# A change to a kernel

A Trainium2 kernel in Tile for eight cores. Each change is traced through the code before it is run; then its result is given, and at the end why.

## The inputs

From the reference program:

~~~python
D_MODEL = 2048
BATCH = 1
SEQ = 256
DEPTH = 1
HEAD_DIM = 128
N_HEADS_DIL = 8
N_HEADS_FOX = 8
D_DIL = N_HEADS_DIL * HEAD_DIM
D_FOX = N_HEADS_FOX * HEAD_DIM
DIL_PATTERNS = ((128, 1), (512, 4), (2048, 16))
MAX_WINDOW = 2048
Q_BLOCK = 128
ROPE_THETA = 500000.0
ROPE_DIM = HEAD_DIM // 4
D_FF = 5632
NORM_EPS = 1e-6
IN_SPLITS = (D_DIL, D_DIL, D_DIL, D_FOX, D_FOX, D_FOX, N_HEADS_FOX, D_MODEL, D_MODEL)
IN_COLS = sum(IN_SPLITS)
kernel_name = "hybrid_dilated_fox_gated_macaron"
_drawn_inputs = setup_float32
def setup_float32(seed: int = 0) -> dict:
    key = jax.random.key(0)
    ks = jax.random.split(key, 20)
    f32 = jnp.float32
    def w(k, shape, fan_in):
        return jax.random.normal(k, shape, f32) * fan_in ** -0.5
    def gain(k):
        return 1.0 + 0.02 * jax.random.normal(k, (DEPTH, D_MODEL), f32)
    return {
        "x": jax.random.normal(ks[0], (BATCH, SEQ, D_MODEL), f32),
        "ffn1_norm": gain(ks[1]),
        "ffn1_w_gate": w(ks[2], (DEPTH, D_MODEL, D_FF), D_MODEL),
        "ffn1_w_up": w(ks[3], (DEPTH, D_MODEL, D_FF), D_MODEL),
        "ffn1_w_down": w(ks[4], (DEPTH, D_FF, D_MODEL), D_FF),
        "mix_norm": gain(ks[5]),
        "w_in": w(ks[6], (DEPTH, D_MODEL, IN_COLS), D_MODEL),
        "b_forget": 4.0 + jax.random.normal(ks[7], (DEPTH, N_HEADS_FOX), f32),
        "b_gate_dil": 0.02 * jax.random.normal(ks[8], (DEPTH, D_MODEL), f32),
        "b_gate_fox": 0.02 * jax.random.normal(ks[9], (DEPTH, D_MODEL), f32),
        "w_proj_dil": w(ks[10], (DEPTH, D_DIL, D_MODEL), D_DIL),
        "w_proj_fox": w(ks[11], (DEPTH, D_FOX, D_MODEL), D_FOX),
        "w_out": w(ks[12], (DEPTH, D_MODEL, D_MODEL), D_MODEL),
        "ffn2_norm": gain(ks[13]),
        "ffn2_w_gate": w(ks[14], (DEPTH, D_MODEL, D_FF), D_MODEL),
        "ffn2_w_up": w(ks[15], (DEPTH, D_MODEL, D_FF), D_MODEL),
        "ffn2_w_down": w(ks[16], (DEPTH, D_FF, D_MODEL), D_FF),
        "final_norm": 1.0 + 0.02 * jax.random.normal(ks[17], (D_MODEL,), f32),
    }
def setup_float32(seed=0):
    import zlib
    import numpy as np
    out = dict(_drawn_inputs(seed))
    spreads = {}
    factors = {'ffn1_norm': 6.193,
     'mix_norm': 8.0,
     'b_gate_dil': 49.476,
     'b_gate_fox': 47.422,
     'ffn2_norm': 7.144,
     'final_norm': 7.996}
    for name, (base, spread) in spreads.items():
        noise = np.random.default_rng([zlib.crc32(name.encode()), seed]).standard_normal(out[name].shape)
        drawn = base * np.exp(spread * noise) if base else spread * noise
        out[name] = __import__('jax').numpy.asarray(drawn.astype(out[name].dtype))
    for name, factor in factors.items():
        out[name] = (out[name] * factor).astype(out[name].dtype)
    return out
def setup_inputs():
    return {k: jnp.asarray(v).astype(jnp.bfloat16) for k, v in setup_float32(0).items()}
~~~

## The kernel

This version passes the check below. Parts that the changes do not touch are left out, as marked.

~~~python
import contextlib
import numpy as np
import ml_dtypes
from concourse import mybir
import concourse.bass as bass
AX = ("core_a", "core_b", "hbm")
ACTF = mybir.ActivationFunctionType
ALU = mybir.AluOpType
ENG = mybir.EngineType
D = 2048
EPS = 1e-6
def input_shard_spec():
    col3 = (None, None, AX)
    return {
        "ffn1_w_gate": col3, "ffn1_w_up": col3, "ffn1_w_down": (None, AX, None),
        "ffn2_w_gate": col3, "ffn2_w_up": col3, "ffn2_w_down": (None, AX, None),
        "w_proj_dil": col3, "w_proj_fox": col3, "w_out": col3,
        "mix_norm": (None, AX), "ffn2_norm": (None, AX),
        "b_gate_dil": (None, AX), "b_gate_fox": (None, AX),
    }
def _tables():
    pos = np.arange(256, dtype=np.float32)
# ... lines 23 to 25 left out
    rope = np.zeros((2, 2, 32, 256), np.float32)
# ... lines 27 to 30 left out
    rope[1, 0] = 1.0
# ... lines 32 to 45 left out
    for ty in range(2):
# ... lines 47 to 49 left out
    ident = np.eye(128, dtype=np.float32)
    u = np.triu(np.ones((128, 128), np.float32))
    u0 = np.concatenate([u, np.ones((128, 128), np.float32)], axis=1)
    shift = np.zeros((128, 240), np.float32)
    same = np.zeros((128, 128), np.float32)
    for i in range(128):
        shift[i, 112 + i % 16] = 1.0
        same[i, i % 16::16] = 1.0
    cb = np.concatenate([rot, u0, shift, same], axis=1)
    sel = np.zeros((8, 128, 4), np.float32)
    for c in range(8):
        sel[c, 0::16, 0] = 1.0
        sel[c, 1 + 2 * (c % 4)::16, 1] = 1.0
        sel[c, 2 + 2 * (c % 4)::16, 2] = 1.0
    return rope, tab, cb.astype(ml_dtypes.bfloat16), ident.astype(ml_dtypes.bfloat16), sel
def kernel(tc, ins, outs):
    nc = tc.nc
    bf, f16, f32 = mybir.dt.bfloat16, mybir.dt.float16, mybir.dt.float32
    rope_n, tab_n, cb_n, id_n, sel_n = _tables()
    rope_d = nc.inline_tensor(rope_n)
# ... lines 70 to 73 left out
    BC = [(b, c) for b in range(2) for c in range(2)]
    SH = 1.0 / 64.0
    with contextlib.ExitStack() as st:
# ... lines 77 to 79 left out
        def psum(dt=f32):
            return pp.tile([128, 512 if dt == f32 else 1024], dt, name="b", tag="b")
        def T(shape, dt, name, **k):
            return pool.tile(shape, dt, name=name, **k)
        def W(shape, dt, name, **k):
            return work.tile(shape, dt, name=name, **{"tag": name, **k})
        ra = {bc: T([128, 8, 128], bf, "ra%d%d" % bc) for bc in BC}
        rx_t = T([128, 4, 8, 128], bf, "rx_t")
        rx = {(b, c): rx_t[:, 2 * b + c] for b, c in BC}
        fin = [rx_t[:, 2 * b:2 * b + 2].rearrange("p a r f -> p (a r f)") for b in range(2)]
        xr = [T([128, 256], f32, f"xr{b}") for b in range(2)]
        ry = {bc: T([128, 8, 128], bf, "ry%d%d" % bc) for bc in BC}
# ... lines 92 to 94 left out
        free_sems = list(cc.sems)
        def exchange(dst, src, **pat):
            sem = free_sems.pop()
            inc = cc.remote_dma_broadcast_einops(dst, src, remote_sem=sem, **pat)
            cc.wait_inc(sem, inc, acquire=[dst])
        def a2a(dst, src):
            exchange(dst, src, rearrange="R p S f -> S p R f")
        def ag(dst, src):
            exchange(dst, src, repeat="R p f -> S p R f")
        st.enter_context(tc.manual_schedule())
        mm = nc.tensor.matmul
        act = nc.scalar.activation
        stt = nc.vector.scalar_tensor_tensor
# ... lines 108 to 110 left out
        mhalf = T([128, 2], f32, "mhalf")
# ... lines 112 to 123 left out
        hT = {"ffn1": h_t[:].bitcast(f16), "ffn2": h_t[:]}
        queue = []
        sync_dep = mybir.DependencyInfo(mybir.DependencyClass.Sync, mybir.DependencyReason.DATA)
        def wdma(out, in_, limit=1 << 20):
            d = nc.sync.dma_start(out=out, in_=in_)
            n = 2
            for e in out.shape:
                n *= e
            if limit:
                tot = n
                for p, pn_ in reversed(queue):
                    tot += pn_
                    if tot > limit:
                        tc.add_manual_dep(d.ins, p.ins.name, sync_dep, reason="bounded queue")
                        break
            queue.append((d, n))
        x_t = T([128, 2, D], bf, "x_t", tag="wg0")
        xsrc = ins["x"][0].rearrange("(b p) d -> p b d", p=128)
        def load_x(q):
            wdma(x_t[:, :, q * 512:(q + 1) * 512], xsrc[:, :, q * 512:(q + 1) * 512], limit=0)
        def gu_tile(pfx):
            return T([128, 16, 1408], bf, pfx + "gu", tag="gu")
        def load_gu(t, pfx, lo, hi):
            for nm, a, b, at in (("gate", 0, 448, 0), ("up", 0, 384, 1024), ("up", 384, 704, 448), ("gate", 448, 704, 768)):
                wdma(t[:, lo:hi, at:at + b - a], ins[f"{pfx}_w_{nm}"][0].rearrange("(k p) f -> p k f", p=128)[:, lo:hi, a:b], limit=(5 << 18) if pfx == "ffn2" else (3 << 20) if lo else 0)
        def gcol(i):
            return i * 128 if i < 3 else 768 + (i - 3) * 128
        def ucol(i):
            return 1024 + i * 128 if i < 3 else 512 + (i - 3) * 128
        def wd_tile(pfx):
            t = T([128, 5, D], bf, pfx + "wd", tag="wd")
            return t, [t[:, k, :] for k in range(5)] + [wdt[:]]
        def load_wd(t, pfx, lo, hi, limit=5 << 18):
            src = ins[pfx + "_w_down"][0]
            wdma(t[:, 0:3, lo:hi], src[0:384, lo:hi].rearrange("(k p) f -> p k f", p=128), limit)
            wdma(t[:, 3:5, lo:hi], src[448:704, lo:hi].rearrange("(k p) f -> p k f", p=128), limit)
            wdma(wdt[0:64, lo:hi], src[384:448, lo:hi], limit)
        load_x(0)
        ident = T([128, 128], bf, "ident")
        nc.scalar.dma_start(out=ident[:], in_=id_d[:])
        ga1 = T([16, 128], bf, "ga1")
        nc.scalar.dma_start(out=ga1[:], in_=ins["ffn1_norm"][0].rearrange("(a b) -> a b", b=128))
        gu1 = gu_tile("ffn1")
        for q in range(8):
            load_gu(gu1, "ffn1", 2 * q, 2 * q + 2)
            if q < 3:
                load_x(q + 1)
        wd1, wd1k = wd_tile("ffn1")
        load_wd(wd1, "ffn1", 0, 1024, 3 << 20)
        load_wd(wd1, "ffn1", 1024, 2048, 3 << 20)
        cbt = T([128, 752], bf, "cbt")
        nc.sync.dma_start(out=cbt[:], in_=cb_d[:])
        rotm, u0, shift, same = cbt[:, 0:128], cbt[:, 128:384], cbt[:, 384:624], cbt[:, 624:752]
        pid = nc.sync.partition_id()
        ty = pid // 4
        hp = pid % 4
        xo_t = T([128, 2, 256], bf, "xo_t")
        nc.sync.dma_start(out=xo_t[:], in_=ins["x"][0, :, bass.ds(pid * 256, 256)].rearrange("(b p) d -> p b d", p=128))
        w_in = ins["w_in"][0]
        nc.sync.dma_start(out=l_wf[:, :, 1:9], in_=w_in[bass.ds(pid * 256, 256), 6144:6152].rearrange("(c p) f -> p c f", p=128))
        wqkv = []
        for j in range(3):
            t = T([128, 16, 256], bf, f"wqkv{j}", tag=f"wqkv{j}")
            for hf in range(4):
                wdma(t[:, hf * 4:(hf + 1) * 4, :],
                     w_in[hf * 512:(hf + 1) * 512, bass.ds(ty * 3072 + hp * 256 + j * 1024, 256)].rearrange("(k p) f -> p k f", p=128), 3 << 18)
            wqkv.append(t)
            if j == 0:
                sel_t = T([128, 4], f32, "sel_t")
                nc.sync.dma_start(out=sel_t[:], in_=sel_d[bass.ds(pid, 1), :, :].rearrange("o p t -> p (o t)"))
            if j == 1:
                rope_t = T([32, 2, 256], f32, "rope_t")
                nc.sync.dma_start(out=rope_t[:], in_=rope_d[bass.ds(ty, 1), :, :, :].rearrange("o c p t -> p (o c) t"))
                tab_t = T([128, 385], f32, "tab_t")
                nc.sync.dma_start(out=tab_t[:], in_=tab_d[bass.ds(ty, 1), :, :].rearrange("o p t -> p (o t)"))
                bfb = T([128, 2], bf, "bfb")
                nc.sync.dma_start(out=bfb[:], in_=ins["b_forget"][:, bass.ds(hp * 2, 2)].to_broadcast([128, 2]))
        def bc(ap, n):
            return ap.rearrange("p (o t) -> p o t", o=1).to_broadcast([ap.shape[0], n, ap.shape[1]])
        xT = T([128, 16, 256], f16, "xT", tag="wg1")
        junk = T([128, D], bf, "junk", tag="snd0")
        ssq = T([128, 2, 4], f32, "ssq")
        dg = T([128, 2, 128], f16, "dg")
        g1c = T([128, 16], f32, "g1c")
        gt = T([128, 8], f32, "gt")
        hb = T([128, 4], f32, "hb")
        est = T([128, 2], f32, "est")
        rt = T([128, 2], f32, "rt")
        identf = T([128, 128], f32, "identf")
        def x_sq(q):
            v = [x_t[:, b, q * 512:(q + 1) * 512] for b in range(2)]
            act(junk[:, 0:512], v[1], ACTF.Square, accum_out=ssq[:, 1, q:q + 1])
            nc.vector.tensor_tensor_reduce(junk[:, 512:1024], v[0], v[0], 1.0, 0.0, ALU.mult, ALU.add, ssq[:, 0, q:q + 1])
        def x_trans(q):
            for half in range(2):
                tp = psum()
                k0 = 4 * q + 2 * half
                for kk in range(2):
                    for b in range(2):
                        mm(tp[:, (kk * 2 + b) * 128:(kk * 2 + b + 1) * 128], x_t[:, b, (k0 + kk) * 128:(k0 + kk + 1) * 128], dg[:, b, :], start=True, stop=True)
                if half:
                    for kk in range(2):
                        act(xT[:, k0 + kk, :], tp[:, kk * 256:(kk + 1) * 256], ACTF.Copy, scale=g1c[:, k0 + kk:k0 + kk + 1])
                else:
                    nc.vector.tensor_tensor(xT[:, k0:k0 + 2, :], tp[:].rearrange("p (k t) -> p k t", k=2),
                                            g1c[:, k0:k0 + 2].rearrange("p (k o) -> p k o", o=1).to_broadcast([128, 2, 256]), ALU.mult)
        gps = psum(bf)
        nc.tensor.transpose(gps[:, 0:16], ga1[:], ident[0:16, 0:16])
        x_sq(0)
        nc.vector.tensor_scalar(est[:], ssq[:, :, 0], 1.0 / 512, EPS, ALU.mult, ALU.add)
        nc.gpsimd.tensor_tensor(est[:], est[:], mhalf[:], ALU.pow)
        nc.vector.tensor_copy(g1c[:], gps[:, 0:16])
        for b in range(2):
            nc.vector.tensor_scalar(dg[:, b, :], ident[:], est[:, b:b + 1], None, ALU.mult)
        x_trans(0)
        ga2 = T([8, 128], bf, "ga2")
        for i, nm in enumerate(("mix_norm", "ffn2_norm", "b_gate_dil", "b_gate_fox")):
            nc.gpsimd.dma_start(out=ga2[2 * i:2 * i + 2, :], in_=ins[nm][0].rearrange("(a b) -> a b", b=128))
        def rstat_full():
            nc.vector.tensor_reduce(rt[:], ssq[:], mybir.AxisListType.X, ALU.add)
            nc.vector.tensor_scalar(rt[:], rt[:], 1.0 / D, EPS, ALU.mult, ALU.add)
            nc.gpsimd.tensor_tensor(rt[:], rt[:], mhalf[:], ALU.pow)
            nc.gpsimd.tensor_copy(identf[:], ident[:])
            e16 = T([128, 2], f16, "e16")
            nc.vector.tensor_copy(e16[:], est[:])
            rr = T([128, 2, 2], f32, "rr")
            nc.vector.tensor_copy(rr[:, 0, :], e16[:])
            nc.vector.reciprocal(rr[:, 0, :], rr[:, 0, :])
            nc.vector.tensor_tensor(rr[:, 0, :], rr[:, 0, :], rt[:], ALU.mult)
            nc.vector.tensor_scalar(rr[:, 1, :], rt[:], 1.0, SH, ALU.min, ALU.mult)
            imt = T([128, 2], f32, "imt")
            nc.vector.reciprocal(imt[:], rr[:, 1, :])
            dgf = W([128, 4, 128], f32, "dgf", tag="big", bufs=3)
            for i in range(4):
                nc.vector.tensor_scalar(dgf[:, i, :], identf[:], rr[:, i // 2, i % 2:i % 2 + 1], None, ALU.mult)
            return dgf, imt
        def rstat_bc(dgf):
            rp = psum()
            mm(rp[:], one_f[:], dgf[:].rearrange("p b t -> p (b t)"), start=True, stop=True)
            rb_ = T([128, 512], f32, "rrb_rmb")
            nc.vector.tensor_copy(rb_[:], rp[:])
            return rb_[:, 0:256], rb_[:, 256:512]
# ... lines 266 to 272 left out
        def glu1_out(h, zu, s):
            stt(h, zu[:, 1, :], SH, s[:], ALU.mult, ALU.mult)
        def glu1_mixed(bank):
            zu = W([64, 2, 256], f32, "zu1", tag="big", bufs=3)
            nc.vector.tensor_tensor(zu[:, 0, :], bank[0:64, 0:256], rrb[0:64, :], ALU.mult)
            nc.vector.tensor_tensor(zu[:, 1, :], bank[64:128, 0:256], rrb[64:128, :], ALU.mult)
            s = W([64, 256], f32, "sl")
            act(s[:], zu[:, 0, :], ACTF.Silu)
            return hT["ffn1"][0:64, 5, :], zu, s
        def view(ap, dt):
            return ap if dt == bf else ap.bitcast(dt)
        KD = (0, 1, 2, 5, 3, 4)
        snds = {}
        def down1(b, c, g):
            if g == 0 and c == 0:
                snds[b] = T([128, 2, 8, 128], f16, f"snd{b}", tag=f"snd{b}")
            ps = psum()
            for ri in range(4):
                m = (g * 4 + ri) * 2 + c
                for k in KD:
                    mm(ps[:, ri * 128:(ri + 1) * 128], wd1k[k][:, m * 128:(m + 1) * 128], hT["ffn1"][:, k, b * 128:(b + 1) * 128], start=(k == 0), stop=(k == 4))
            o = snds[b][:, c, g * 4:g * 4 + 4, :].rearrange("p a f -> p (a f)")
            if g:
                nc.vector.tensor_copy(o, ps[:])
                a2a(view(ra[b, c][:], f16), snds[b][:, c])
            else:
                act(o, ps[:], ACTF.Copy)
        def reduce_x(src, mul, xin, xout):
            rs = W([128, 128], f32, "rs")
            nc.vector.tensor_reduce(rs[:], src.rearrange("p s f -> p f s"), mybir.AxisListType.X, ALU.add)
            stt(xout, rs[:], mul, xin, ALU.mult, ALU.add)
        sqs = {}
        def square(xs, b, c):
            if c == 0:
                sqs[b] = W([128, 2, 128], bf, "sq")
            act(sqs[b][:, c, :], xs, ACTF.Square)
        def stats(b, stage, xg=None):
            ps = psum()
            for c in range(2):
                mm(ps[:, 0:128], l_one[:], sqs[b][:, c, :], start=(c == 0), stop=(c == 1 and xg is None))
            if xg is not None:
                for c in range(2):
                    mm(ps[:, 0:128], l_wf[:, c, :], xg[b, c][:], start=False, stop=(c == 1))
            ss = W([16, 128], f32, "ss")
            nc.vector.tensor_copy(ss[:], ps[0:16, 0:128])
            exchange(st_r[stage][b][:], ss[:], repeat="R p f -> S (R p) f")
        def rtok(stage, b, name, inv=None):
            ps = psum()
            mm(ps[:, 0:4], st_r[stage][b][:], sel_t[:], start=True, stop=True)
            t = W([128, 1], f32, "rtv")
            nc.vector.tensor_scalar(t[:], ps[:, 0:1], 1.0 / D, EPS, ALU.mult, ALU.add)
            r = T([128, 1], f32, name)
            nc.gpsimd.tensor_tensor(r[:], t[:], mhalf[:, 0:1], ALU.pow)
            if inv is not None:
                nc.vector.tensor_tensor(r[:], r[:], inv, ALU.mult)
            return r, ps
        def rdiag(rt_):
            dgr = W([128, 128], f32, "dgr")
            nc.vector.tensor_scalar(dgr[:], identf[:], rt_[:], None, ALU.mult)
            return dgr
        def rbc(dgr, name):
            ps = psum()
            mm(ps[:, 0:128], one_f[:], dgr[:], start=True, stop=True)
            r = T([128, 128], f32, name)
            nc.vector.tensor_copy(r[:], ps[:, 0:128])
            return r
        banks = [psum() for _ in range(5)]
        mb = psum()
        def gu1_mixed(ks):
            for k in ks:
                mm(mb[:, 0:256], gu1[:, k, 384:512], xT[:, k, :], start=(k == 0), stop=(k == 15))
        def gu1_pair(i, ks):
            for j, col in enumerate((gcol(i), ucol(i))):
                for k in ks:
                    mm(banks[i][:, j * 256:(j + 1) * 256], gu1[:, k, col:col + 128], xT[:, k, :],
                       start=(k == 0 and j == 0), stop=(k == 15), skip_group_check=True)
        def gu1_all(ks):
            gu1_mixed(ks)
            for i in range(5):
                gu1_pair(i, ks)
# ... lines 353 to 372 left out
        act(warm[:], warm[:], ACTF.Exp)
        xres = T([128, 2, 2, 128], f32, "xres", tag="xres_x2")
        tp = psum(bf)
        for b in range(2):
            for c in range(2):
                nc.tensor.transpose(tp[:, (b * 2 + c) * 128:(b * 2 + c + 1) * 128], xo_t[:, b, c * 128:(c + 1) * 128], ident[:])
        nc.vector.tensor_copy(xres[:].rearrange("p b c t -> p (b c t)"), tp[:, 0:512])
        x1 = T([128, 2, 2, 128], f32, "x1")
        xg = {}
        def x1_piece(b, c):
            reduce_x(view(ra[b, c][:], f16), 0.5 / SH, xres[:, b, c, :], x1[:, b, c, :])
            xg[b, c] = T([128, 128], f16, "xg%d%d" % (b, c), tag="xg%d%d" % (b, c))
            stt(xg[b, c][:], x1[:, b, c, :], gt[:, c:c + 1], rmb[:, b * 128:(b + 1) * 128], ALU.mult, ALU.mult)
            ag(view(rx[b, c], f16), xg[b, c][:])
            square(x1[:, b, c, :], b, c)
        down1(0, 0, 0)
        down1(0, 1, 0)
        down1(0, 0, 1)
        down1(0, 1, 1)
        down1(1, 0, 0)
        x1_piece(0, 0)
        down1(1, 0, 1)
        x1_piece(0, 1)
        down1(1, 1, 0)
        down1(1, 1, 1)
        stats(0, 0, xg)
        x1_piece(1, 0)
        wg = []
        for j in range(2):
            t = T([128, 16, 256], bf, f"wg{j}", tag=f"wg{j}")
            for hf in range(4):
                wdma(t[:, hf * 4:(hf + 1) * 4, :],
                     w_in[hf * 512:(hf + 1) * 512, bass.ds(pid * 256 + 6152 + j * 2048, 256)].rearrange("(k p) f -> p k f", p=128), 3 << 18)
            wg.append(t)
        wp = []
        for j, nm in enumerate(("w_proj_dil", "w_proj_fox")):
            t = T([128, 8, 256], bf, f"wp{j}", tag=f"snd{j}")
            wdma(t[:], ins[nm][0].rearrange("(k p) f -> p k f", p=128))
            wp.append(t)
        gu2 = gu_tile("ffn2")
        for q in range(4):
            load_gu(gu2, "ffn2", 4 * q, 4 * q + 4)
        x1_piece(1, 1)
        def chunks(t, b, dt=bf):
            return [view(t[b, c][:], dt)[:, R, :] for c in range(2) for R in range(8)]
        KO = [2 * R + c for c in range(2) for R in range(8)]
        qk = T([128, 4, 256], f16, "qk")
        v = T([128, 2, 256], bf, "v")
        scale = 128 ** -0.5
        lu = [T([128, 2, 128 * (2 - b)], f32, f"lu{b}") for b in range(2)]
        mc = [T([128, 2, 128 * (b + 1)], f32, f"mc{b}") for b in range(2)]
        rb, rtk, fl, psq = {}, {}, {}, {}
        def qk_mm(b, js):
            xc = chunks(rx, b, f16)
            if b not in psq:
                psq[b] = psum()
            for j in js:
                for k in range(16):
                    mm(psq[b][:, j * 128:(j + 1) * 128], wqkv[j // 2][:, KO[k], (j % 2) * 128:(j % 2 + 1) * 128], xc[k], start=(k == 0), stop=(k == 15))
        def r_mm(b):
            rtk[b], fl[b] = rtok(0, b, f"rmk{b}", imt[:, b:b + 1])
        def r_bc(b):
            rb[b] = rbc(rdiag(rtk[b]), f"rm{b}")
        z = T([128, 2, 2], f32, "fz")
        az = T([128, 2, 2], f32, "faz")
        def forget_a():
            for b in range(2):
                stt(z[:, b, :], fl[b][:, 1:3], rtk[b][:], bfb[:], ALU.mult, ALU.add)
            stt(az[:], z[:], -1.0, z[:], ALU.mult, ALU.max)
            act(az[:], az[:], ACTF.Exp, scale=-1.0)
            act(az[:], az[:], ACTF.Ln, bias=1.0)
        def forget_b():
            nc.vector.tensor_scalar(z[:], z[:], 0.0, None, ALU.min)
            nc.vector.tensor_tensor(z[:], az[:], z[:], ALU.subtract)
            nc.vector.tensor_scalar(z[:], z[:], tab_t[:, 0:1], None, ALU.mult)
            for b in range(2):
                for h in range(2):
                    nc.vector.tensor_scalar(lu[b][:, h, :], u0[:, 0:128 * (2 - b)], z[:, b, h:h + 1], None, ALU.mult)
        def qk_evac(b):
            tok = slice(b * 128, (b + 1) * 128)
            stt(qk[:, 0:2, tok], psq[b][:, 0:256].rearrange("p (a t) -> p a t", t=128), scale, bc(rb[b][:], 2), ALU.mult, ALU.mult)
            nc.vector.tensor_tensor(qk[:, 2:4, tok], psq[b][:, 256:512].rearrange("p (a t) -> p a t", t=128), bc(rb[b][:], 2), ALU.mult)
        def v_mm(b):
            xc = chunks(rx, b, f16)
            psv = psum()
            for k in range(16):
                mm(psv[:, 0:256], xc[k], wqkv[2][:, KO[k], :], start=(k == 0), stop=(k == 15))
            act(v[:, b, :], psv[:, 0:256], ACTF.Copy, scale=rtk[b][:])
        def rope(b):
            tok = slice(b * 128, (b + 1) * 128)
            psr = psum()
            mm(psr[:], rotm, qk[:, :, tok], start=True, stop=True)
            tq = W([32, 4, 128], f32, "tq", tag="big", bufs=3)
            nc.gpsimd.tensor_tensor(tq[:], qk[0:32, :, tok], bc(rope_t[:, 0, tok], 4), ALU.mult)
            tr = W([32, 4, 128], f32, "tr", tag="big", bufs=3)
            nc.vector.tensor_tensor(tr[:], psr[0:32, :].rearrange("p (a t) -> p a t", t=128), bc(rope_t[:, 1, tok], 4), ALU.mult)
            nc.vector.tensor_tensor(qk[0:32, :, tok], tq[:], tr[:], ALU.add)
        def bias():
            psc = psum()
            for h in range(2):
                mm(psc[:, h * 256 + 128:(h + 1) * 256], one_f[:], lu[0][:, h, 128:256], start=True, stop=False)
                mm(psc[:, h * 256 + 128:(h + 1) * 256], one_f[:], lu[1][:, h, :], start=False, stop=True)
                mm(psc[:, h * 256:h * 256 + 128], one_f[:], lu[0][:, h, 0:128], start=True, stop=True)
            pv = psc[:].rearrange("p (h t) -> p h t", h=2)
            for b in range(2):
                w = 128 * (b + 1)
                nc.vector.tensor_tensor(mc[b][:], pv[:, :, 0:w], bc(tab_t[:, 1 + 128 * b:1 + 128 * b + w], 2), ALU.add)
        pn = {}
        smx = {}
        def scores(b):
            w = 128 * (b + 1)
            ps = psum()
            for h in range(2):
                mm(ps[:, h * w:(h + 1) * w], qk[:, h, b * 128:(b + 1) * 128], qk[:, 2 + h, 0:w], start=True, stop=True)
            smx[b] = []
            for h in range(2):
                sc = W([128, w], f32, "sc%d" % b)
                nm = W([128, 1], f32, "nm")
                nc.vector.tensor_tensor_reduce(sc[:], ps[:, h * w:(h + 1) * w], mc[b][:, h, :], -1.0, 3.0e38, ALU.add, ALU.min, nm[:])
                den = W([128, 1], f32, "den%d" % b)
                act(sc[:], sc[:], ACTF.Exp, bias=nm[:], scale=-1.0, accum_out=den[:])
                smx[b].append((sc, den))
        def softmax(b):
            for h in range(2):
                sc, den = smx[b][h]
                rd = W([128, 1], f32, "rd")
                nc.vector.reciprocal(rd[:], den[:])
                pb = W([128, 128 * (b + 1)], bf, f"pb{b}")
                nc.vector.tensor_scalar(pb[:], sc[:], rd[:], None, ALU.mult)
                pn[b, h] = pb
        pts = {}
        def att_t(b):
            w = 128 * (b + 1)
            pst = psum(bf)
            for h in range(2):
                for kb in range(b + 1):
                    nc.tensor.transpose(pst[:, h * w + kb * 128:h * w + (kb + 1) * 128], pn[b, h][:, kb * 128:(kb + 1) * 128], ident[:])
            pts[b] = W([128, 512], bf, "pt")
            nc.vector.tensor_copy(pts[b][:, 0:w], pst[:, 0:w])
            act(pts[b][:, w:2 * w], pst[:, w:2 * w], ACTF.Copy)
        def att_v(b):
            w = 128 * (b + 1)
            psy = psum()
            for h in range(2):
                for kb in range(b + 1):
                    mm(psy[:, h * 128:(h + 1) * 128], v[:, kb, h * 128:(h + 1) * 128], pts[b][:, h * w + kb * 128:h * w + (kb + 1) * 128], start=(kb == 0), stop=(kb == b))
            for h in range(2):
                ys = T([128, 128], bf, "ys%d%d" % (b, h))
                if h:
                    act(ys[:], psy[:, 128:256], ACTF.Copy)
                else:
                    nc.vector.tensor_copy(ys[:], psy[:, 0:128])
                ag(ry[b, h][:], ys[:])
        th = [T([128, 4, 128], f16, f"th{b}") for b in range(2)]
        psg = {}
        def gates(b, j):
            if j == 0:
                psg[b] = psum()
            xc = chunks(rx, b, f16)
            for k in range(16):
                mm(psg[b][:, j * 128:(j + 1) * 128], wg[j // 2][:, KO[k], (j % 2) * 128:(j % 2 + 1) * 128], xc[k], start=(k == 0), stop=(k == 15))
        def gates_fin(b):
            gz = W([128, 4, 128], f32, "gz", tag="big", bufs=3)
            nc.vector.tensor_tensor(gz[:], psg[b][:].rearrange("p (a t) -> p a t", t=128), bc(rb[b][:], 4), ALU.mult)
            for j in range(4):
                act(th[b][:, j, :], gz[:, j, :], ACTF.Tanh, bias=hb[:, j:j + 1], scale=0.5)
        def proj(b):
            ps = psum()
            t = W([128, 4, 128], f32, "mt", tag="big", bufs=3)
            for c in range(2):
                for br in range(2):
                    o = (c * 2 + br) * 128
                    for h in range(2):
                        for R in range(4):
                            mm(ps[:, o:o + 128], wp[br][:, 2 * R + h, c * 128:(c + 1) * 128], ry[b, h][:, 4 * br + R, :], start=(h == 0 and R == 0), stop=(h == 1 and R == 3))
                stt(t[:, 2 * c:2 * c + 2, :], th[b][:].rearrange("p (r c) t -> p c r t", c=2)[:, c], 1.0,
                    ps[:, c * 256:(c + 1) * 256].rearrange("p (r t) -> p r t", r=2), ALU.add, ALU.mult)
                ms = T([128, 128], bf, "ms%d%d" % (b, c))
                nc.vector.tensor_tensor(ms[:], t[:, 2 * c, :], t[:, 2 * c + 1, :], ALU.add)
                ag(ra[b, c][:], ms[:])
        def wout(b):
            mcx = chunks(ra, b)
            for c in range(2):
                ps = psum()
                for k in range(16):
                    mm(ps[:, 0:128], wo[:, KO[k], c * 128:(c + 1) * 128], mcx[k], start=(k == 0), stop=(k == 15))
                stt(x2[:, b, c, :], ps[:, 0:128], 0.5, x1[:, b, c, :], ALU.mult, ALU.add)
                t = T([128, 128], bf, "xh%d%d" % (b, c), tag="xg%d%d" % (b, c))
                act(t[:], x2[:, b, c, :], ACTF.Copy, scale=gt[:, 2 + c:3 + c])
                ag(rx[b, c], t[:])
                square(x2[:, b, c, :], b, c)
        def x2_tokens(b):
            ps = psum()
            for c in range(2):
                mm(ps[:, c * 128:(c + 1) * 128], x2[:, b, c, :], identf[:], start=True, stop=True)
            t = W([128, 256], f32, "x2s", tag="sl")
            nc.vector.tensor_copy(t[:], ps[:, 0:256])
            exchange(xr[b][:], t[:], rearrange="R (S p) f -> S (R p) f")
        qk_mm(0, range(2))
        r_mm(0)
        qk_mm(0, range(2, 4))
        r_bc(0)
        qk_evac(0)
        v_mm(0)
        stats(1, 0, xg)
        rope(0)
        qk_mm(1, range(2))
        r_mm(1)
        r_bc(1)
        forget_a()
        qk_mm(1, range(2, 4))
        qk_evac(1)
        v_mm(1)
        wo = T([128, 16, 256], bf, "wo", tag="wqkv2")
        for hf in range(2):
            wdma(wo[:, hf * 8:(hf + 1) * 8, :], ins["w_out"][0, hf * 1024:(hf + 1) * 1024, :].rearrange("(k p) f -> p k f", p=128))
        rope(1)
        forget_b()
        gates(0, 0)
        bias()
        scores(0)
        scores(1)
        softmax(0)
        gates(0, 1)
        gates(0, 2)
        softmax(1)
        att_t(0)
        gates(0, 3)
        att_v(0)
        gates_fin(0)
        gates(1, 0)
        att_t(1)
        gates(1, 1)
        att_v(1)
        gates(1, 2)
        proj(0)
        gates(1, 3)
        gates_fin(1)
        proj(1)
        x2 = T([128, 2, 2, 128], f32, "x2", tag="xres_x2")
        wd2, wd2k = wd_tile("ffn2")
        load_wd(wd2, "ffn2", 0, 1024)
        load_wd(wd2, "ffn2", 1024, 2048)
        act(warm[:], warm[:], ACTF.Silu)
        wout(0)
        wout(1)
        r2 = {}
        def glu2(bank, i, r, b, pairs):
            zu = W([128, 2 * pairs, 128], bf, "zu")
            nc.vector.tensor_tensor(zu[:], bank[:, 0:256 * pairs].rearrange("p (a t) -> p a t", t=128), bc(r, 2 * pairs), ALU.mult)
            zv = zu[:].rearrange("p (a g) t -> p a g t", g=2)
            s = W([128, pairs, 128], bf, "s2")
            act(s[:], zv[:, :, 0, :], ACTF.Silu)
            nc.vector.tensor_tensor(hT["ffn2"][:, i:i + pairs, b * 128:(b + 1) * 128], zv[:, :, 1, :], s[:], ALU.mult)
        def glu2_mixed(bank, r, b):
# ... lines 628 to 632 left out
            nc.vector.tensor_tensor(hT["ffn2"][0:64, 5, b * 128:(b + 1) * 128], z[:, 1, :], s[:], ALU.mult)
        def gu2_pair(ps, i, a, b, cs=(0, 1)):
            xc = chunks(rx, b)
            for j, col in enumerate((gcol(i), ucol(i))):
                o = (a * 2 + j) * 128
                for k in range(16):
                    mm(ps[:, o:o + 128], gu2[:, KO[k], col:col + 128], xc[k], start=(k == 0), stop=(k == 15))
        def gu2_mixed(b):
            xc = chunks(rx, b)
            ps = psum()
            for k in range(16):
                mm(ps[:, 0:128], gu2[:, KO[k], 384:512], xc[k], start=(k == 0), stop=(k == 15))
            return ps
        gfin = T([128, 256], bf, "gfin")
        for j in range(8):
            nc.sync.dma_start(out=gfin[16 * j:16 * j + 16, :], in_=ins["final_norm"][j * 256:(j + 1) * 256].rearrange("(o f) -> o f", o=1).to_broadcast([16, 256]))
        p0 = psum()
        gu2_pair(p0, 0, 0, 0)
        stats(0, 1)
        gu2_pair(p0, 1, 1, 0)
        pm = gu2_mixed(0)
        r2k0, _ = rtok(1, 0, "r2k0")
        d0 = rdiag(r2k0)
        stats(1, 1)
        p1 = psum()
        gu2_pair(p1, 2, 0, 0)
        r2[0] = rbc(d0, "r20")
        glu2(p0, 0, r2[0][:], 0, 2)
        gu2_pair(p1, 3, 1, 0)
        r2k1, _ = rtok(1, 1, "r2k1")
        d1 = rdiag(r2k1)
# ... lines 664 to 671 left out
        pm = gu2_mixed(1)
        glu2_mixed(pm, r2[1][:], 1)
        for i in (0, 2):
            ps = psum()
            gu2_pair(ps, i, 0, 1)
            gu2_pair(ps, i + 1, 1, 1)
            glu2(ps, i, r2[1][:], 1, 2)
        ps = psum()
        gu2_pair(ps, 4, 0, 1)
        glu2(ps, 4, r2[1][:], 1, 1)
        samef = T([128, 128], f32, "samef")
        nc.gpsimd.tensor_copy(samef[:], same)
        def down2(b, half):
            if half == 0:
                snds[b] = T([128, D], bf, f"sndb{b}", tag=f"snd{b}")
            for dq in (2 * half, 2 * half + 1):
                ps = psum()
                for k in KD:
                    mm(ps[:], hT["ffn2"][:, k, b * 128:(b + 1) * 128], wd2k[k][:, dq * 512:(dq + 1) * 512], start=(k == 0), stop=(k == 4))
                o = snds[b][:, dq * 512:(dq + 1) * 512]
                if dq % 2:
                    nc.vector.tensor_copy(o, ps[:])
                else:
                    act(o, ps[:], ACTF.Copy)
            exchange(ry[b, half][:].rearrange("p a f -> p (a f)"), snds[b][:, half * 1024:(half + 1) * 1024], rearrange="R (S p) f -> S (R p) f")
        red = {}
        def reduce_tok(b, half):
            if half == 0:
                red[b] = psum()
            src = ry[b, half][:].rearrange("p a f -> p (a f)")
            for j in range(4 * half, 4 * half + 4):
                mm(red[b][:, 0:256], shift[:, 112 - 16 * j:240 - 16 * j], src[:, (j % 4) * 256:(j % 4 + 1) * 256], start=(j == 0), stop=(j == 7))
        def finish(b):
            x3 = W([128, 256], f32, "x3", tag="sc")
            stt(x3[:], red[b][:, 0:256], 0.5, xr[b][:], ALU.mult, ALU.add)
            jk = W([128, 256], f32, "x3sq", tag="sl")
            sq = T([128, 1], f32, f"sq3{b}")
            act(jk[:], x3[:], ACTF.Square, accum_out=sq[:])
            ps = psum()
            mm(ps[:, 0:1], samef[:], sq[:], start=True, stop=True)
            r = T([128, 1], f32, f"r3{b}")
            nc.vector.tensor_tensor(x3[:], x3[:], gfin[:], ALU.mult)
            nc.vector.tensor_scalar(r[:], ps[:, 0:1], 1.0 / D, EPS, ALU.mult, ALU.add)
            nc.gpsimd.tensor_tensor(r[:], r[:], mhalf[:, 0:1], ALU.pow)
            o = T([128, 256], bf, f"o{b}")
            nc.vector.tensor_scalar(o[:], x3[:], r[:], None, ALU.mult)
            exchange(fin[b].rearrange("p (j f) -> p j f", j=8), o[:], repeat="R (j p) f -> S (R p) j f", sizes={"j": 8})
            nc.sync.dma_start(out=outs[0][0, b * 128:(b + 1) * 128, :], in_=fin[b])
        down2(0, 0)
        down2(0, 1)
        down2(1, 0)
        reduce_tok(0, 0)
        reduce_tok(0, 1)
        down2(1, 1)
        finish(0)
        reduce_tok(1, 0)
        reduce_tok(1, 1)
        finish(1)
~~~

## The check

Each version is built for the chip and then run in the instruction-level simulator with its race detector on. The run must end, and the outputs must be finite and agree with the reference within bounds. A version can fail by a data race, a semaphore race, a deadlock, NaN or inf, wrong values, a read of memory that it has not written, or a refusal by the build. The simulator fills memory that was never written with NaN and refuses most reads of bytes that still belong to an earlier tile. Tile gives a tile its slot at its first write; tiles of one tag take their slots in the order in which the code first writes them, while other ready work may be reordered; a deadlock over slots is found when the kernel is built.

## Change 1, to the kernel above

~~~diff
--- before.py
+++ after.py
@@ -58,7 +58,7 @@
     cb = np.concatenate([rot, u0, shift, same], axis=1)
     sel = np.zeros((8, 128, 4), np.float32)
     for c in range(8):
-        sel[c, 0::16, 0] = 1.0
+        sel[c, 0::16, 0] = 1.0 / D
         sel[c, 1 + 2 * (c % 4)::16, 1] = 1.0
         sel[c, 2 + 2 * (c % 4)::16, 2] = 1.0
     return rope, tab, cb.astype(ml_dtypes.bfloat16), ident.astype(ml_dtypes.bfloat16), sel
@@ -143,9 +143,11 @@
             wdma(x_t[:, :, q * 512:(q + 1) * 512], xsrc[:, :, q * 512:(q + 1) * 512], limit=0)
         def gu_tile(pfx):
             return T([128, 16, 1408], bf, pfx + "gu", tag="gu")
-        def load_gu(t, pfx, lo, hi):
-            for nm, a, b, at in (("gate", 0, 448, 0), ("up", 0, 384, 1024), ("up", 384, 704, 448), ("gate", 448, 704, 768)):
-                wdma(t[:, lo:hi, at:at + b - a], ins[f"{pfx}_w_{nm}"][0].rearrange("(k p) f -> p k f", p=128)[:, lo:hi, a:b], limit=(5 << 18) if pfx == "ffn2" else (3 << 20) if lo else 0)
+        def load_gu(t, pfx, lo, hi, parts=range(4), limit=3 << 20):
+            cols = (("gate", 0, 448, 0), ("up", 0, 384, 1024), ("up", 384, 704, 448), ("gate", 448, 704, 768))
+            for i in parts:
+                nm, a, b, at = cols[i]
+                wdma(t[:, lo:hi, at:at + b - a], ins[f"{pfx}_w_{nm}"][0].rearrange("(k p) f -> p k f", p=128)[:, lo:hi, a:b], limit)
         def gcol(i):
             return i * 128 if i < 3 else 768 + (i - 3) * 128
         def ucol(i):
@@ -165,7 +167,7 @@
         nc.scalar.dma_start(out=ga1[:], in_=ins["ffn1_norm"][0].rearrange("(a b) -> a b", b=128))
         gu1 = gu_tile("ffn1")
         for q in range(8):
-            load_gu(gu1, "ffn1", 2 * q, 2 * q + 2)
+            load_gu(gu1, "ffn1", 2 * q, 2 * q + 2, limit=(3 << 20) if q else 0)
             if q < 3:
                 load_x(q + 1)
         wd1, wd1k = wd_tile("ffn1")
@@ -186,7 +188,7 @@
             t = T([128, 16, 256], bf, f"wqkv{j}", tag=f"wqkv{j}")
             for hf in range(4):
                 wdma(t[:, hf * 4:(hf + 1) * 4, :],
-                     w_in[hf * 512:(hf + 1) * 512, bass.ds(ty * 3072 + hp * 256 + j * 1024, 256)].rearrange("(k p) f -> p k f", p=128), 3 << 18)
+                     w_in[hf * 512:(hf + 1) * 512, bass.ds(ty * 3072 + hp * 256 + j * 1024, 256)].rearrange("(k p) f -> p k f", p=128), 1 << 19)
             wqkv.append(t)
             if j == 0:
                 sel_t = T([128, 4], f32, "sel_t")
@@ -210,10 +212,13 @@
         est = T([128, 2], f32, "est")
         rt = T([128, 2], f32, "rt")
         identf = T([128, 128], f32, "identf")
+        samef = T([128, 128], f32, "samef")
+        def rsqrt(out, mean):
+            nc.gpsimd.scalar_tensor_tensor(out, mean, EPS, mhalf[:, 0:out.shape[1]], ALU.add, ALU.pow)
         def x_sq(q):
             v = [x_t[:, b, q * 512:(q + 1) * 512] for b in range(2)]
-            act(junk[:, 0:512], v[1], ACTF.Square, accum_out=ssq[:, 1, q:q + 1])
-            nc.vector.tensor_tensor_reduce(junk[:, 512:1024], v[0], v[0], 1.0, 0.0, ALU.mult, ALU.add, ssq[:, 0, q:q + 1])
+            act(junk[:, 0:512], v[1], ACTF.Square, scale=512 ** -0.5, accum_out=ssq[:, 1, q:q + 1])
+            nc.vector.tensor_tensor_reduce(junk[:, 512:1024], v[0], v[0], 1.0 / 512, 0.0, ALU.mult, ALU.add, ssq[:, 0, q:q + 1])
         def x_trans(q):
             for half in range(2):
                 tp = psum()
@@ -230,8 +235,7 @@
         gps = psum(bf)
         nc.tensor.transpose(gps[:, 0:16], ga1[:], ident[0:16, 0:16])
         x_sq(0)
-        nc.vector.tensor_scalar(est[:], ssq[:, :, 0], 1.0 / 512, EPS, ALU.mult, ALU.add)
-        nc.gpsimd.tensor_tensor(est[:], est[:], mhalf[:], ALU.pow)
+        rsqrt(est[:], ssq[:, :, 0])
         nc.vector.tensor_copy(g1c[:], gps[:, 0:16])
         for b in range(2):
             nc.vector.tensor_scalar(dg[:, b, :], ident[:], est[:, b:b + 1], None, ALU.mult)
@@ -241,9 +245,10 @@
             nc.gpsimd.dma_start(out=ga2[2 * i:2 * i + 2, :], in_=ins[nm][0].rearrange("(a b) -> a b", b=128))
         def rstat_full():
             nc.vector.tensor_reduce(rt[:], ssq[:], mybir.AxisListType.X, ALU.add)
-            nc.vector.tensor_scalar(rt[:], rt[:], 1.0 / D, EPS, ALU.mult, ALU.add)
-            nc.gpsimd.tensor_tensor(rt[:], rt[:], mhalf[:], ALU.pow)
+            nc.vector.tensor_scalar(rt[:], rt[:], 0.25, None, ALU.mult)
+            rsqrt(rt[:], rt[:])
             nc.gpsimd.tensor_copy(identf[:], ident[:])
+            nc.gpsimd.tensor_copy(samef[:], same)
             e16 = T([128, 2], f16, "e16")
             nc.vector.tensor_copy(e16[:], est[:])
             rr = T([128, 2, 2], f32, "rr")
@@ -297,10 +302,16 @@
                 a2a(view(ra[b, c][:], f16), snds[b][:, c])
             else:
                 act(o, ps[:], ACTF.Copy)
-        def reduce_x(src, mul, xin, xout):
-            rs = W([128, 128], f32, "rs")
-            nc.vector.tensor_reduce(rs[:], src.rearrange("p s f -> p f s"), mybir.AxisListType.X, ALU.add)
-            stt(xout, rs[:], mul, xin, ALU.mult, ALU.add)
+        def reduce_x(src, mul, xin, xout, pe):
+            if pe:
+                ps = psum()
+                for R in range(8):
+                    mm(ps[:, 0:128], ident[:], src[:, R, :], start=(R == 0), stop=(R == 7))
+                stt(xout, ps[:, 0:128], mul, xin, ALU.mult, ALU.add)
+            else:
+                rs = W([128, 128], f32, "rs")
+                nc.vector.tensor_reduce(rs[:], src.rearrange("p s f -> p f s"), mybir.AxisListType.X, ALU.add)
+                stt(xout, rs[:], mul, xin, ALU.mult, ALU.add)
         sqs = {}
         def square(xs, b, c):
             if c == 0:
@@ -319,10 +330,8 @@
         def rtok(stage, b, name, inv=None):
             ps = psum()
             mm(ps[:, 0:4], st_r[stage][b][:], sel_t[:], start=True, stop=True)
-            t = W([128, 1], f32, "rtv")
-            nc.vector.tensor_scalar(t[:], ps[:, 0:1], 1.0 / D, EPS, ALU.mult, ALU.add)
             r = T([128, 1], f32, name)
-            nc.gpsimd.tensor_tensor(r[:], t[:], mhalf[:, 0:1], ALU.pow)
+            rsqrt(r[:], ps[:, 0:1])
             if inv is not None:
                 nc.vector.tensor_tensor(r[:], r[:], inv, ALU.mult)
             return r, ps
@@ -380,20 +389,20 @@
         x1 = T([128, 2, 2, 128], f32, "x1")
         xg = {}
         def x1_piece(b, c):
-            reduce_x(view(ra[b, c][:], f16), 0.5 / SH, xres[:, b, c, :], x1[:, b, c, :])
+            reduce_x(view(ra[b, c][:], f16), 0.5 / SH, xres[:, b, c, :], x1[:, b, c, :], (b, c) != (0, 0))
             xg[b, c] = T([128, 128], f16, "xg%d%d" % (b, c), tag="xg%d%d" % (b, c))
             stt(xg[b, c][:], x1[:, b, c, :], gt[:, c:c + 1], rmb[:, b * 128:(b + 1) * 128], ALU.mult, ALU.mult)
             ag(view(rx[b, c], f16), xg[b, c][:])
             square(x1[:, b, c, :], b, c)
         down1(0, 0, 0)
+        down1(0, 0, 1)
         down1(0, 1, 0)
-        down1(0, 0, 1)
         down1(0, 1, 1)
         down1(1, 0, 0)
         x1_piece(0, 0)
         down1(1, 0, 1)
+        down1(1, 1, 0)
         x1_piece(0, 1)
-        down1(1, 1, 0)
         down1(1, 1, 1)
         stats(0, 0, xg)
         x1_piece(1, 0)
@@ -402,7 +411,7 @@
             t = T([128, 16, 256], bf, f"wg{j}", tag=f"wg{j}")
             for hf in range(4):
                 wdma(t[:, hf * 4:(hf + 1) * 4, :],
-                     w_in[hf * 512:(hf + 1) * 512, bass.ds(pid * 256 + 6152 + j * 2048, 256)].rearrange("(k p) f -> p k f", p=128), 3 << 18)
+                     w_in[hf * 512:(hf + 1) * 512, bass.ds(pid * 256 + 6152 + j * 2048, 256)].rearrange("(k p) f -> p k f", p=128), 1 << 19)
             wg.append(t)
         wp = []
         for j, nm in enumerate(("w_proj_dil", "w_proj_fox")):
@@ -411,8 +420,7 @@
             wp.append(t)
         gu2 = gu_tile("ffn2")
         for q in range(4):
-            load_gu(gu2, "ffn2", 4 * q, 4 * q + 4)
-        x1_piece(1, 1)
+            load_gu(gu2, "ffn2", 4 * q, 4 * q + 4, (0, 1), 5 << 18)
         def chunks(t, b, dt=bf):
             return [view(t[b, c][:], dt)[:, R, :] for c in range(2) for R in range(8)]
         KO = [2 * R + c for c in range(2) for R in range(8)]
@@ -537,16 +545,16 @@
             for j in range(4):
                 act(th[b][:, j, :], gz[:, j, :], ACTF.Tanh, bias=hb[:, j:j + 1], scale=0.5)
         def proj(b):
-            ps = psum()
             t = W([128, 4, 128], f32, "mt", tag="big", bufs=3)
             for c in range(2):
+                ps = psum()
                 for br in range(2):
-                    o = (c * 2 + br) * 128
+                    o = br * 128
                     for h in range(2):
                         for R in range(4):
                             mm(ps[:, o:o + 128], wp[br][:, 2 * R + h, c * 128:(c + 1) * 128], ry[b, h][:, 4 * br + R, :], start=(h == 0 and R == 0), stop=(h == 1 and R == 3))
                 stt(t[:, 2 * c:2 * c + 2, :], th[b][:].rearrange("p (r c) t -> p c r t", c=2)[:, c], 1.0,
-                    ps[:, c * 256:(c + 1) * 256].rearrange("p (r t) -> p r t", r=2), ALU.add, ALU.mult)
+                    ps[:, 0:256].rearrange("p (r t) -> p r t", r=2), ALU.add, ALU.mult)
                 ms = T([128, 128], bf, "ms%d%d" % (b, c))
                 nc.vector.tensor_tensor(ms[:], t[:, 2 * c, :], t[:, 2 * c + 1, :], ALU.add)
                 ag(ra[b, c][:], ms[:])
@@ -566,53 +574,54 @@
             for c in range(2):
                 mm(ps[:, c * 128:(c + 1) * 128], x2[:, b, c, :], identf[:], start=True, stop=True)
             t = W([128, 256], f32, "x2s", tag="sl")
-            nc.vector.tensor_copy(t[:], ps[:, 0:256])
+            nc.vector.tensor_scalar(t[:], ps[:, 0:256], 2.0, None, ALU.mult)
             exchange(xr[b][:], t[:], rearrange="R (S p) f -> S (R p) f")
-        qk_mm(0, range(2))
+        qk_mm(0, (0,))
+        x1_piece(1, 1)
+        qk_mm(0, (1, 2))
         r_mm(0)
-        qk_mm(0, range(2, 4))
+        qk_mm(0, (3,))
+        stats(1, 0, xg)
+        v_mm(0)
         r_bc(0)
         qk_evac(0)
-        v_mm(0)
-        stats(1, 0, xg)
+        qk_mm(1, (0, 1))
+        r_mm(1)
         rope(0)
-        qk_mm(1, range(2))
-        r_mm(1)
+        qk_mm(1, (2, 3))
         r_bc(1)
         forget_a()
-        qk_mm(1, range(2, 4))
         qk_evac(1)
+        gates(0, 0)
+        rope(1)
+        forget_b()
         v_mm(1)
         wo = T([128, 16, 256], bf, "wo", tag="wqkv2")
         for hf in range(2):
             wdma(wo[:, hf * 8:(hf + 1) * 8, :], ins["w_out"][0, hf * 1024:(hf + 1) * 1024, :].rearrange("(k p) f -> p k f", p=128))
-        rope(1)
-        forget_b()
-        gates(0, 0)
+        for q in range(4):
+            load_gu(gu2, "ffn2", 4 * q, 4 * q + 4, (2, 3), 3 << 18)
         bias()
         scores(0)
+        gates(0, 1)
         scores(1)
         softmax(0)
-        gates(0, 1)
         gates(0, 2)
         softmax(1)
         att_t(0)
         gates(0, 3)
         att_v(0)
-        gates_fin(0)
         gates(1, 0)
         att_t(1)
         gates(1, 1)
         att_v(1)
+        gates_fin(0)
         gates(1, 2)
-        proj(0)
         gates(1, 3)
         gates_fin(1)
+        proj(0)
         proj(1)
         x2 = T([128, 2, 2, 128], f32, "x2", tag="xres_x2")
-        wd2, wd2k = wd_tile("ffn2")
-        load_wd(wd2, "ffn2", 0, 1024)
-        load_wd(wd2, "ffn2", 1024, 2048)
         act(warm[:], warm[:], ACTF.Silu)
         wout(0)
         wout(1)
@@ -643,14 +652,23 @@
             for k in range(16):
                 mm(ps[:, 0:128], gu2[:, KO[k], 384:512], xc[k], start=(k == 0), stop=(k == 15))
             return ps
+        p0, pm = psum(), psum()
+        xc = chunks(rx, 0)
+        for h in range(2):
+            for o, col in enumerate((gcol(0), ucol(0), gcol(1), ucol(1))):
+                for k in range(8 * h, 8 * h + 8):
+                    first = mm(p0[:, o * 128:(o + 1) * 128], gu2[:, KO[k], col:col + 128], xc[k], start=(k == 0 and o == 0), stop=(k == 15), skip_group_check=True)
+            for k in range(8 * h, 8 * h + 8):
+                mm(pm[:, 0:128], gu2[:, KO[k], 384:512], xc[k], start=(k == 0), stop=(k == 15))
+            if h == 0:
+                stats(0, 1)
+        wd2, wd2k = wd_tile("ffn2")
+        load_wd(wd2, "ffn2", 0, 1024)
+        load_wd(wd2, "ffn2", 1024, 2048)
+        tc.add_manual_dep(queue[-6][0].ins, first.ins.name, sync_dep, reason="after the exchange")
         gfin = T([128, 256], bf, "gfin")
         for j in range(8):
             nc.sync.dma_start(out=gfin[16 * j:16 * j + 16, :], in_=ins["final_norm"][j * 256:(j + 1) * 256].rearrange("(o f) -> o f", o=1).to_broadcast([16, 256]))
-        p0 = psum()
-        gu2_pair(p0, 0, 0, 0)
-        stats(0, 1)
-        gu2_pair(p0, 1, 1, 0)
-        pm = gu2_mixed(0)
         r2k0, _ = rtok(1, 0, "r2k0")
         d0 = rdiag(r2k0)
         stats(1, 1)
@@ -679,51 +697,45 @@
         ps = psum()
         gu2_pair(ps, 4, 0, 1)
         glu2(ps, 4, r2[1][:], 1, 1)
-        samef = T([128, 128], f32, "samef")
-        nc.gpsimd.tensor_copy(samef[:], same)
-        def down2(b, half):
-            if half == 0:
+        def down2(b, dq):
+            if dq == 0:
                 snds[b] = T([128, D], bf, f"sndb{b}", tag=f"snd{b}")
-            for dq in (2 * half, 2 * half + 1):
-                ps = psum()
-                for k in KD:
-                    mm(ps[:], hT["ffn2"][:, k, b * 128:(b + 1) * 128], wd2k[k][:, dq * 512:(dq + 1) * 512], start=(k == 0), stop=(k == 4))
-                o = snds[b][:, dq * 512:(dq + 1) * 512]
-                if dq % 2:
-                    nc.vector.tensor_copy(o, ps[:])
-                else:
-                    act(o, ps[:], ACTF.Copy)
-            exchange(ry[b, half][:].rearrange("p a f -> p (a f)"), snds[b][:, half * 1024:(half + 1) * 1024], rearrange="R (S p) f -> S (R p) f")
+            ps = psum()
+            for k in KD:
+                mm(ps[:], hT["ffn2"][:, k, b * 128:(b + 1) * 128], wd2k[k][:, dq * 512:(dq + 1) * 512], start=(k == 0), stop=(k == 4))
+            o = snds[b][:, dq * 512:(dq + 1) * 512]
+            nc.vector.tensor_copy(o[:, 0:256], ps[:, 0:256])
+            act(o[:, 256:512], ps[:, 256:512], ACTF.Copy)
+            dst = ry[b, dq // 2][:].rearrange("p a f -> p (a f)")[:, dq % 2 * 512:dq % 2 * 512 + 512]
+            exchange(dst, o, rearrange="R (S p) f -> S (R p) f")
         red = {}
-        def reduce_tok(b, half):
-            if half == 0:
+        def reduce_tok(b, dq):
+            if dq == 0:
                 red[b] = psum()
-            src = ry[b, half][:].rearrange("p a f -> p (a f)")
-            for j in range(4 * half, 4 * half + 4):
-                mm(red[b][:, 0:256], shift[:, 112 - 16 * j:240 - 16 * j], src[:, (j % 4) * 256:(j % 4 + 1) * 256], start=(j == 0), stop=(j == 7))
+                mm(red[b][:, 0:256], identf[:], xr[b][:], start=True, stop=False)
+            src = ry[b, dq // 2][:].rearrange("p a f -> p (a f)")
+            for j in (2 * dq, 2 * dq + 1):
+                mm(red[b][:, 0:256], shift[:, 112 - 16 * j:240 - 16 * j], src[:, (j % 4) * 256:(j % 4 + 1) * 256], start=False, stop=(j == 7))
         def finish(b):
-            x3 = W([128, 256], f32, "x3", tag="sc")
-            stt(x3[:], red[b][:, 0:256], 0.5, xr[b][:], ALU.mult, ALU.add)
             jk = W([128, 256], f32, "x3sq", tag="sl")
             sq = T([128, 1], f32, f"sq3{b}")
-            act(jk[:], x3[:], ACTF.Square, accum_out=sq[:])
+            act(jk[:], red[b][:, 0:256], ACTF.Square, scale=0.5 * D ** -0.5, accum_out=sq[:])
+            x3 = W([128, 256], f32, "x3", tag="sc1")
+            stt(x3[:], red[b][:, 0:256], 0.5, gfin[:], ALU.mult, ALU.mult)
             ps = psum()
             mm(ps[:, 0:1], samef[:], sq[:], start=True, stop=True)
             r = T([128, 1], f32, f"r3{b}")
-            nc.vector.tensor_tensor(x3[:], x3[:], gfin[:], ALU.mult)
-            nc.vector.tensor_scalar(r[:], ps[:, 0:1], 1.0 / D, EPS, ALU.mult, ALU.add)
-            nc.gpsimd.tensor_tensor(r[:], r[:], mhalf[:, 0:1], ALU.pow)
+            rsqrt(r[:], ps[:, 0:1])
             o = T([128, 256], bf, f"o{b}")
             nc.vector.tensor_scalar(o[:], x3[:], r[:], None, ALU.mult)
             exchange(fin[b].rearrange("p (j f) -> p j f", j=8), o[:], repeat="R (j p) f -> S (R p) j f", sizes={"j": 8})
             nc.sync.dma_start(out=outs[0][0, b * 128:(b + 1) * 128, :], in_=fin[b])
-        down2(0, 0)
-        down2(0, 1)
-        down2(1, 0)
-        reduce_tok(0, 0)
-        reduce_tok(0, 1)
-        down2(1, 1)
+        for dq in range(4):
+            down2(0, dq)
+        for dq in range(4):
+            down2(1, dq)
+            reduce_tok(0, dq)
         finish(0)
-        reduce_tok(1, 0)
-        reduce_tok(1, 1)
+        for dq in range(4):
+            reduce_tok(1, dq)
         finish(1)
~~~

### Trace

1. The diff hunk by hunk.
- `sel[c, 0::16, 0]` becomes `1.0 / D`: column 0 of `sel_t`, read by `rtok`.
- `load_gu` gains `parts` and `limit`; the ffn1 call keeps its limits; the `wqkv` and `wg` loads go to `1 << 19`.
- `samef` moves up and is written in `rstat_full`; a new `rsqrt` runs one `nc.gpsimd.scalar_tensor_tensor`.
- `x_sq` folds 1/512 into its squares; `est`, `rt`, `rtok` and `finish` use `rsqrt`.
- `reduce_x` gains a PE path with one PSUM bank.
- `down1`, `x1_piece`, q/k/v, gates, `proj` and `stats` calls are reordered; `proj` takes a bank per `c`.
- gu2 parts 2 and 3 load later; `x2_tokens` sends 2·x2.
- The first ffn2 matmuls are written out over `p0` and `pm`; wd2 loads follow with a manual dependency.
- `down2` and `reduce_tok` go by `dq`; `finish` reads `red[b]` directly, and `x3` takes tag `sc1`.

2. Scale bookkeeping. Before, `est` = (sum/512 + EPS)^p, with `mhalf` as the exponent. Now ACT squares with `scale=512 ** -0.5`, and the DVE form multiplies by `1.0 / 512`, so `ssq[:, :, 0]` already holds the mean of 512 elements. For `rt`, four means are added and multiplied by 0.25, giving sum/2048. For `rtok`, the 1/D sits in `sel` column 0, so `ps[:, 0:1]` is the mean. Columns 1 and 2, which feed `fl[b][:, 1:3]`, are untouched. The arithmetic is equivalent.

3. The operands of `rsqrt`. The line is `nc.gpsimd.scalar_tensor_tensor(out, mean, EPS, mhalf[:, 0:out.shape[1]], ALU.add, ALU.pow)`: (mean + EPS) pow mhalf. First trip: `rsqrt(est[:], ssq[:, :, 0])`; `out` is [128, 2], `mean` is [128, 2] of `ssq` with a step of 4 elements, `mhalf[:, 0:2]` is [128, 2]. `ssq`, `est` and `mhalf` come from `T`, that is `pool.tile`, not from `pp.tile` as the tiles of `psum()` do, so they lie in SBUF. The second call, `rsqrt(rt[:], rt[:])`, is element for element in SBUF too. Those two are legal as to memory.

4. A middle trip: `rtok(0, 0, "rmk0", ...)` from `r_mm(0)`. The lines are `ps = psum()`, `mm(ps[:, 0:4], st_r[stage][b][:], sel_t[:], start=True, stop=True)` and `rsqrt(r[:], ps[:, 0:1])`. `psum()` returns `pp.tile([128, 512 ...])`, the pool from which every matmul output in the kernel comes, and TensorE writes only PSUM. Is the read of `ps[:, 0:1]` allowed on this engine? Before, DVE did it: `nc.vector.tensor_scalar(t[:], ps[:, 0:1], 1.0 / D, EPS, ...)` put the value in the SBUF tile `rtv`, and only then did `nc.gpsimd.tensor_tensor(r[:], t[:], ...)` run. The change removes that DVE hop, so a Pool instruction now names a PSUM tile as its input. The Trainium skill's "PSUM — Partial Sum Buffer" states that GpSimd has no PSUM port at all, for reading or writing, and that an instruction on it with a PSUM operand fails the back end's verifier. The engine is named explicitly as `nc.gpsimd`, not left to automatic choice, so nothing moves it to another engine. This suspicion does not close.

5. How often step 4 occurs. `rtok` runs for stage 0, b = 0 and 1, and for stage 1 as `r2k0` and `r2k1`. The last trips are `finish(0)` and `finish(1)`, each with `ps = psum()`, `mm(ps[:, 0:1], samef[:], sq[:], ...)` and `rsqrt(r[:], ps[:, 0:1])`. That makes six instructions in straight-line Python, none of them conditional at run time.

6. `reduce_x` on PE. `ident` is bf16 and `src` is f16 viewed over `ra`; the pair bf16 by f16 already occurs in `down1`. Eight matmuls, start at R = 0, stop at R = 7, sum the pieces in fp32. `stt(xout, ps[:, 0:128], mul, xin, ...)` has one PSUM tensor input and one in SBUF, on DVE, which may read PSUM.

7. `p0` accumulation. `start` holds only at o = 0, k = 0, which clears the bank's bits; o = 1, 2, 3 at k = 0 find the bits clear and overwrite. In h = 1, k = 8..15 add. The columns are disjoint: 0-127, 128-255, 256-383, 384-511. `pm` is another bank, and `stats(0, 1)` takes a third. The parts of gu2 read here: `gcol(0)`, `gcol(1)` = 0, 128 from part 0; `ucol(0)`, `ucol(1)` = 1024, 1152 from part 1; the mixed 384:512 needs gate 384-447 (part 0) and up at 448 (part 2); parts 0 and 1 are issued before by the first `load_gu` loop for ffn2, part 2 by the later one.

8. `tc.add_manual_dep(queue[-6][0].ins, ...)`: two `load_wd` calls append three entries each, so `queue[-6]` is the first wd2 load. It waits for the matmul `first`, and that matmul reads `gu2` and `rx`, not `wd2`; no cycle shows there.

9. The tail. `xr` holds 2·x2, added through `identf` with `start=True`; j = 0..7 add with `start=False`; 0.5·red = x2 + 0.5·ffn. The square scale `0.5 * D ** -0.5` gives x3²/D, summed by `samef`. The values agree with the old form. ACT and DVE both read the `red[b]` bank; Tile serializes two engines on one bank. `samef` is written from `same` in `rstat_full`, whose call is among lines left out.

10. Semaphores. `free_sems.pop()` ran 32 times before (a2a 4, xg 4, stats 4, ys 4, ms 4, xh 4, x2 2, down2 4, fin 2). `down2` now exchanges 8 times, so 36. The length of `cc.sems` is in a line left out; no verdict rests on it.

11. Weighing. The GpSimd read of PSUM in `rtok` is certain on every schedule and is met while the kernel is being built, before any run could show a race or a value. The semaphore count is only possible and would also fall in the build. The other places trace as consistent. The forecast is a refusal by the build over `rsqrt(r[:], ps[:, 0:1])`.

Verdict before the run: the build refuses it (chance of passing: 4 in 100).

### Result

The version was refused by the build.

~~~text
ValueError: I-238: Engine Pool is invalid for TensorScalarPtr instruction. Must be DVE. A scalar_tensor_tensor runs only on the Vector engine (DVE), and the compiler refuses the program. Use nc.vector.scalar_tensor_tensor
~~~

## Why change 1 failed

Another version passed the same check. Against the failing version:

~~~diff
--- before.py
+++ after.py
@@ -214,7 +214,8 @@
         identf = T([128, 128], f32, "identf")
         samef = T([128, 128], f32, "samef")
         def rsqrt(out, mean):
-            nc.gpsimd.scalar_tensor_tensor(out, mean, EPS, mhalf[:, 0:out.shape[1]], ALU.add, ALU.pow)
+            nc.vector.tensor_scalar(out, mean, EPS, None, ALU.add)
+            nc.gpsimd.tensor_tensor(out, out, mhalf[:, 0:out.shape[1]], ALU.pow)
         def x_sq(q):
             v = [x_t[:, b, q * 512:(q + 1) * 512] for b in range(2)]
             act(junk[:, 0:512], v[1], ACTF.Square, scale=512 ** -0.5, accum_out=ssq[:, 1, q:q + 1])
~~~

The change's new helper issues `nc.gpsimd.scalar_tensor_tensor(out, mean, EPS, mhalf[:, 0:out.shape[1]], ALU.add, ALU.pow)`. The message states the deciding rule: a `scalar_tensor_tensor` is a TensorScalarPtr instruction that runs only on the Vector engine, and the Pool engine is invalid for it. The opcode on that engine is refused whatever the memory of its operands, so the call `rsqrt(est[:], ssq[:, :, 0])`, with `ssq`, `est` and `mhalf` all tiles of `pool`, breaks the rule as much as the calls on PSUM do. The message does not name the call, but the version before the change built, and the helper's line is the only `scalar_tensor_tensor` on Pool that the change adds, so the refused call is one of the helper's.

The old code did the two operations apart: a `nc.vector.tensor_scalar` and then `nc.gpsimd.tensor_tensor(..., ALU.pow)`. The repair returns to that: `nc.vector.tensor_scalar(out, mean, EPS, None, ALU.add)`, then `nc.gpsimd.tensor_tensor(out, out, mhalf[:, 0:out.shape[1]], ALU.pow)`. The first line moves the fused opcode's add to DVE; the second keeps only a two-tensor operation on Pool.

The same two lines also remove a separate fault. In `rtok` and `finish`, `mean` is `ps[:, 0:1]`, a PSUM tile, which GpSimd cannot read by the Trainium skill's PSUM page; DVE now reads it. The repair cures both and silences nothing.

On a chip. The build refuses this version, so no program exists and nothing reaches a chip.

The trace in hindsight. The outcome was reached by a wrong cause: step 4 decided on GpSimd reading PSUM at `rsqrt(r[:], ps[:, 0:1])`, but the build refused the opcode on Pool. The PSUM read is a real second fault by the skill page, not run on its own; the passing version lacks it. Step 3 is incomplete, not false: "Those two are legal as to memory" holds, yet the engine's right to the instruction was never tested, and both calls break the message's rule too. Step 11's "over `rsqrt(r[:], ps[:, 0:1])`" is therefore wrong about what is refused. Its "The other places trace as consistent" is false as well, since the `est` and `rt` calls issue the same invalid instruction.

Step 5's six calls recount: four of `rtok`, two of `finish`. Step 10's old total of 32 recounts (4+4+4+4+4+4+2+4+2), and 36 after; the passing version keeps the 36 exchanges, so that doubt closes. Steps 3, 9 and 10 touch left-out lines.

To carry over. When a change fuses operations into one instruction or moves one to another engine, check first that the engine has that instruction at all, here `scalar_tensor_tensor` on Pool, and then that it can reach each operand's memory, PSUM for GpSimd included.
